# A change to a kernel

A Trainium2 kernel in raw Bass for eight cores. Each change is traced through the code before it is run; then its result is given, and at the end why.

## The inputs

From the reference program:

~~~python
D_MODEL = 1024
BATCH = 16
SEQ = 4096
DEPTH = 1
CHUNK = 64
Q_BLOCK = 128
FOX_HEADS = 8
FOX_HEAD_DIM = 64
FOX_WIDTH = FOX_HEADS * FOX_HEAD_DIM
RET_HEADS = 4
RET_HEAD_DIM = 128
RET_WIDTH = RET_HEADS * RET_HEAD_DIM
D_MIX = FOX_WIDTH + RET_WIDTH
SPLIT_SIZES = [FOX_WIDTH, FOX_WIDTH, FOX_WIDTH, FOX_WIDTH, FOX_HEADS, RET_WIDTH, RET_WIDTH, RET_WIDTH, RET_WIDTH]
D_IN = sum(SPLIT_SIZES)
ROPE_BASE = 10000.0
NORM_EPS = 1e-6
GN_EPS = 1e-5
def setup_inputs(seed: int = 0) -> dict:
    key = jax.random.key(seed)
    kx, kg1, kin, kfb, kout, kg2 = jax.random.split(key, 6)
    x = jax.random.normal(kx, (BATCH, SEQ, D_MODEL), jnp.float32)
    pre_norm_gain = 1.0 + 0.02 * jax.random.normal(kg1, (DEPTH, D_MODEL), jnp.float32)
    w_in = jax.random.normal(kin, (DEPTH, D_MODEL, D_IN), jnp.float32) * (D_MODEL ** -0.5)
    fox_forget_bias = jnp.linspace(1.0, 6.0, FOX_HEADS, dtype=jnp.float32)[None, :] + 0.01 * jax.random.normal(kfb, (DEPTH, FOX_HEADS), jnp.float32)
    w_out = jax.random.normal(kout, (DEPTH, D_MIX, D_MODEL), jnp.float32) * (D_MIX ** -0.5)
    post_norm_gain = 1.0 + 0.02 * jax.random.normal(kg2, (DEPTH, D_MODEL), jnp.float32)
    return {"x": x, "pre_norm_gain": pre_norm_gain, "w_in": w_in, "fox_forget_bias": fox_forget_bias, "w_out": w_out, "post_norm_gain": post_norm_gain}
~~~

## The kernel

This version passes the check below. Parts that the changes do not touch are left out, as marked.

~~~python
import math
from contextlib import ExitStack
import numpy as np
import ml_dtypes
import concourse.bass as bass
import concourse.mybir as mybir
from concourse.bass_utils import run_bass_kernel_spmd
F32 = mybir.dt.float32
BF16 = mybir.dt.bfloat16
ALU = mybir.AluOpType
AF = mybir.ActivationFunctionType
D_MODEL = 1024
D_IN = 4104
FOX_HEADS = 8
RET_HEADS = 4
NORM_EPS = 1e-6
GN_EPS = 1e-5
N_CORES = 8
N_PT = 2
N_VS = 5
VS_AHEAD = 2
COL = {"fq": 0, "fk": 512, "fv": 1024, "fz": 1536, "ff": 2048, "rq": 2056, "rk": 2568, "rv": 3080, "rz": 3592}
def bcast_ap(ap, dims):
    return bass.AP(tensor=ap.tensor, offset=ap.offset, ap=[list(d) for d in dims])
def make_consts(seq_len):
    lg = np.log1p(-np.exp(np.linspace(math.log(1.0 / 32), math.log(1.0 / 512), RET_HEADS))).astype(np.float32)
    lg64 = lg.astype(np.float64)
    ident = np.eye(128, dtype=np.float32).astype(ml_dtypes.bfloat16)
    s_idx = np.arange(128)[:, None]
    t_idx = np.arange(128)[None, :]
    maskneg = np.where(s_idx <= t_idx, 0.0, -30000.0).astype(np.float32).astype(ml_dtypes.bfloat16)
    triu = (s_idx <= t_idx).astype(np.float32)
    j = np.arange(128)[:, None].astype(np.float64)
    i = np.arange(128)[None, :].astype(np.float64)
    seen = (i // 64) >= (j // 64)
    dT = np.zeros((128, RET_HEADS, 128), np.float32)
    for h in range(RET_HEADS):
        dT[:, h, :] = np.where(seen, np.exp(lg64[h] * (np.abs(i - j) - 128.0 + j - i)), 0.0).astype(np.float32)
    il = np.arange(128, dtype=np.float64)
    kdec = np.stack([np.exp(lg64[h] * (127.0 - il)) * (128.0 ** -0.5) for h in range(RET_HEADS)], 1).astype(np.float32)
    epsg = np.stack([GN_EPS * np.exp(-2.0 * lg64[h] * (il + 1.0)) for h in range(RET_HEADS)], 1).astype(np.float32)
    g128 = np.tile(np.exp(lg64 * 128.0).astype(np.float32)[None, :], (128, 1))
    rdec = np.ascontiguousarray(np.concatenate([kdec, epsg, g128], axis=1))
    half = 64
    inv = (1.0 / (10000.0 ** (np.arange(half, dtype=np.float32) / half))).astype(np.float32)
    ang = np.arange(seq_len, dtype=np.float32)[:, None] * inv[None, :]
    cossin = np.concatenate([np.cos(ang), np.sin(ang)], axis=1).astype(np.float32)
    return dict(ident=ident, maskneg=maskneg, triu=triu, dT=dT.reshape(128, RET_HEADS * 128), rdec=rdec, cossin=cossin)
class Groups:
    def __init__(self, NSEQ, NT):
        self.NP = NT // 2
        self.n_pairs = NSEQ * self.NP
        self.first = []
        self.of = []
        for p in range(self.n_pairs):
            self.first.append(len(self.of))
            for hp in range(4):
                for jj in range(p % self.NP + 1):
                    self.of.append((p, hp, jj))
        self.first.append(len(self.of))
        self.n = len(self.of)
    def number(self, p, hp, jj):
        return self.first[p] + hp * (p % self.NP + 1) + jj
    def is_last(self, k):
        p, hp, jj = self.of[k]
        return jj == p % self.NP
TAKER = {"xt": "uT", "ff": "f_add", "cumsum": "csum", "rq": "rot_q", "rk": "rot_k", "rv": "rvs", "rz": "gate_r", "rt": "rT",
         "sc": "Sd", "kv": "st", "ro": "oret", "fqk0": "fqk0_out", "fqk1": "fqk1_out", "fqk2": "fqk2_out", "fqk3": "fqk3_out",
         "fv": "fv_out", "fz": "gate_f", "mt": "mixT", "out0": "og0", "out1": "og1"}
def make_plan(NSEQ, NT):
    gr = Groups(NSEQ, NT)
    TP = gr.n_pairs
# ... lines 73 to 89 left out
    def flush(limit):
        now = sorted((d for d in late if d[0] <= limit), key=lambda d: d[0])
        late[:] = [d for d in late if d[0] > limit]
        for due, entry in now:
            plan.append(entry)
    for it in range(TP + 3):
        A = it if it < TP else None
        B = it - 1 if 0 <= it - 1 < TP else None
        C = it - 2 if 0 <= it - 2 < TP else None
        D = it - 3 if 0 <= it - 3 < TP else None
        units = []
        def one(cost, stage, g, *after):
            units.append((cost, [(stage, g, 0)], after))
        def two(stage, g, *after):
            units.append((0.86, [(stage, g, 0)], ()))
            units.append((0.86, [(stage, g, 1)], after))
        def other(*entries):
            units.append((0.0, [], [(0, x) for x in entries]))
        def rotated(x, stage, g):
            two(stage, g, (1, ("rot_" + x, g, 0)), (1, ("radd_" + x, g, 0)))
        def ret_out(g):
            one(0.5, "ro", g, (0, ("oret", g, 0)), (1, ("bn", g, 0)), (2, ("stb", g, 0)), (2, ("gr", g, 0)), (4, ("gn", g, 0)))
        def output(half, g):
            after = [(1, ("osq%d" % half, g, 0)), (1, ("og%d" % half, g, 0))]
            if half == 1:
                after += [(2, ("post", g, 0)), (3, ("store", g, 0))]
                if g + 1 < 2 * TP:
                    after.append((3, ("reload", g + 1, 0)))
            two("out%d" % half, g, *after)
        if A is not None:
            other(("load", 2 * A, 0))
        if D == 0:
            other(("reload", 0, 0))
        if B is not None:
            a, b = 2 * B, 2 * B + 1
            one(0.5, "ff", B, (0, ("f_add", B, 0)), (1, ("lf", B, 0)))
            rotated("q", "rq", a)
        if C is not None:
            two("fz", 2 * C, (1, ("tanh_f", 2 * C, 0)), (1, ("gate_f", 2 * C, 0)))
        if A is not None:
            other(("square", 2 * A, 0))
        if B is not None:
            rotated("k", "rk", a)
        if A is not None:
            other(("xn", 2 * A, 0))
        if C is not None:
            two("fz", 2 * C + 1, (1, ("tanh_f", 2 * C + 1, 0)), (1, ("gate_f", 2 * C + 1, 0)))
        if D is not None:
            one(0.44, "mt", 2 * D, (0, ("mixT", 2 * D, 0)))
        if B is not None:
            two("rv", a, (1, ("rvs", a, 0)))
            one(0.63, "cumsum", B, (0, ("csum", B, 0)))
        if D is not None:
            output(0, 2 * D)
        if A is not None:
            one(0.44, "xt", 2 * A, (0, ("uT", 2 * A, 0)))
            other(("load", 2 * A + 1, 0))
        if B is not None:
            one(0.44, "rt", a, (0, ("rT", a, 0)))
        if D is not None:
            output(1, 2 * D)
        if B is not None:
            two("rz", a, (1, ("tanh_r", a, 0)), (1, ("gate_r", a, 0)))
            one(0.22, "sc", a, (0, ("Sd", a, 0)))
        if D is not None:
            one(0.44, "mt", 2 * D + 1, (0, ("mixT", 2 * D + 1, 0)))
        if B is not None:
            one(0.22, "kv", a, (0, ("st", a, 0)))
            rotated("q", "rq", b)
            ret_out(a)
        if D is not None:
            output(0, 2 * D + 1)
        if B is not None:
            rotated("k", "rk", b)
        if D is not None:
            output(1, 2 * D + 1)
        if A is not None:
            other(("square", 2 * A + 1, 0))
        if B is not None:
            two("rv", b, (1, ("rvs", b, 0)))
        if A is not None:
            other(("xn", 2 * A + 1, 0))
        if B is not None:
            one(0.44, "rt", b, (0, ("rT", b, 0)))
            two("fqk0", B, (1, ("fqk0_out", B, 0)))
            one(0.22, "sc", b, (0, ("Sd", b, 0)))
            two("fqk1", B, (1, ("fqk1_out", B, 0)))
            one(0.22, "kv", b, (0, ("st", b, 0)))
            two("rz", b, (1, ("tanh_r", b, 0)), (1, ("gate_r", b, 0)))
            ret_out(b)
        if A is not None:
            one(0.44, "xt", 2 * A + 1, (0, ("uT", 2 * A + 1, 0)))
        if B is not None:
            two("fqk2", B, (1, ("fqk2_out", B, 0)))
            two("fqk3", B, (1, ("fqk3_out", B, 0)))
            two("fv", a, (1, ("fv_out", a, 0)))
            two("fv", b, (1, ("fv_out", b, 0)))
        n = gr.first[C + 1] - gr.first[C] if C is not None else (2 if it == TP + 2 else 0)
        total = sum(u[0] for u in units)
        early = min(n, 2)
        rest = n - early
        spent, given = 0.0, 0
        for cost, pe, after in units:
            if cost > 0.0 and early > 0:
                for _ in range(early if C is None else 1):
                    att_step(C)
                    early -= 1
            else:
                while early == 0 and given < rest and (given + 0.5) / rest * total <= spent:
                    att_step(C)
                    given += 1
            plan.extend(pe)
            spent += cost
            for delay, entry in after:
                late.append((clock["unit"] + delay, entry))
            flush(clock["unit"])
# ... lines 206 to 220 left out
        for stage, g, part in plan:
# ... lines 222 to 229 left out
def build_nc(NSEQ, NT):
    nc = bass.Bass("TRN2", target_bir_lowering=False, dynamic_dma_scratch_size=4096)
    NTOK = NSEQ * NT * 128
    SEQL = NT * 128
    NG = NSEQ * NT
    assert NT % 2 == 0
    x_d = nc.dram_tensor("x", [NTOK, D_MODEL], F32, kind="ExternalInput").ap()
    win_d = nc.dram_tensor("w_in", [D_MODEL, D_IN], F32, kind="ExternalInput").ap()
    wout_d = nc.dram_tensor("w_out", [D_MODEL, D_MODEL], F32, kind="ExternalInput").ap()
    g1t_d = nc.dram_tensor("g1t", [128, 8], F32, kind="ExternalInput").ap()
    g2_d = nc.dram_tensor("g2", [1, D_MODEL], F32, kind="ExternalInput").ap()
    fb_d = nc.dram_tensor("fb", [1, FOX_HEADS], F32, kind="ExternalInput").ap()
    ident_d = nc.dram_tensor("ident", [128, 128], BF16, kind="ExternalInput").ap()
    mask_d = nc.dram_tensor("maskneg", [128, 128], BF16, kind="ExternalInput").ap()
    triu_d = nc.dram_tensor("triu", [128, 128], F32, kind="ExternalInput").ap()
    dT_d = nc.dram_tensor("dT", [128, 512], F32, kind="ExternalInput").ap()
    rdec_d = nc.dram_tensor("rdec", [128, 12], F32, kind="ExternalInput").ap()
    cs_d = nc.dram_tensor("cossin", [SEQL, 128], F32, kind="ExternalInput").ap()
    y_d = nc.dram_tensor("y", [NTOK, D_MODEL], F32, kind="ExternalOutput").ap()
# ... lines 249 to 251 left out
    NP = gr.NP
    th_no = {}
    for stage, g, part in plan:
        if stage in ("tanh_r", "tanh_f"):
            th_no[stage, g] = len(th_no) + 1
    es = ExitStack()
    def sb(name, shape, dt):
        return es.enter_context(nc.sbuf_tensor(name, shape, dt))
    def ps(name, shape, dt):
        return es.enter_context(nc.psum_tensor(name, shape, dt))
    def sem(name):
        return es.enter_context(nc.semaphore(name))
    with es:
        W = sb("W", [128, 8, D_IN], BF16)
        WO = sb("WO", [128, 8, D_MODEL], BF16)
        KT = sb("KT", [128, 4, SEQL], BF16)
        VA = sb("VA", [128, NT, FOX_HEADS, 65], BF16)
# ... lines 269 to 273 left out
        xin = sb("xin", [128, 1024], F32)
        xres = sb("xres", [128, 1024], F32)
        o_sb = sb("o_sb", [128, 1024], F32)
        xn = sb("xn", [128, 1024], BF16)
        uT = [sb(f"uT{k}", [128, 8, 256], BF16) for k in range(2)]
        QT = [sb(f"QT{k}", [128, 4, 256], BF16) for k in range(2)]
# ... lines 280 to 285 left out
        rv = sb("rv", [128, 512], BF16)
# ... lines 287 to 291 left out
        PT = sb("PT", [128, N_PT, 2, 512], BF16)
        VS = sb("VS", [128, N_VS, 2, 2, 65], BF16)
# ... lines 294 to 300 left out
        cst = sb("cst", [128, 2, 128], F32)
        ss = sb("ss", [128, 4], F32)
        so = sb("so", [128, 4], F32)
        sp4 = sb("sp4", [128, 8], F32)
        fx = sb("fx", [128, 2, 8], F32)
# ... lines 306 to 308 left out
        orec = sb("orec", [128, 4], F32)
        negh = sb("negh", [128, 4], F32)
        bn = sb("bn", [128, 4, 8], F32)
        pj = [ps(f"pj{i}", [128, 512], F32) for i in range(2)]
        pS = [ps(f"pS{i}", [128, 2, 512], F32) for i in range(2)]
        pO = [ps(f"pO{i}", [128, 512], F32) for i in range(2)]
        const_in = sem("const_in")
        w_in_sem = [sem(f"w_in{k}") for k in range(8)]
        w_out_sem = sem("w_out_in")
        x_in = sem("x_in")
        cs_in = [sem(f"cs_in{k}") for k in range(2)]
        xres_in = sem("xres_in")
        y_out = sem("y_out")
        pool_init = sem("pool_init")
        pj_full = [sem(f"pj_full{k}") for k in range(2)]
        pj_taken = [sem(f"pj_taken{k}") for k in range(2)]
        s_full = sem("s_full")
        pt_full = sem("pt_full")
        vs_full = sem("vs_full")
        pv_done = sem("pv_done")
        o_taken = sem("o_taken")
        mulf_done = sem("mulf_done")
        sq_done = sem("sq_done")
        xn_done = sem("xn_done")
        lf_done = sem("lf_done")
        aw_done = sem("aw_done")
        w_done = sem("w_done")
        radd_done = sem("radd_done")
        th_done = sem("th_done")
        st_ready = sem("st_ready")
# ... lines 339 to 341 left out
        osq_done = sem("osq_done")
        add_done = sem("add_done")
        dve_own = sem("dve_own")
        act_own = sem("act_own")
        pool_own = sem("pool_own")
        def bank16(b):
            return pj[b][:, :].bitcast(BF16).rearrange("p (a b) -> p a b", a=8)
        def wait_full(e, stage, g):
            b, n = ring[stage, g]
            e.wait_ge(pj_full[b], n)
            return pj[b], b
        def wait_taken(e, stage, g):
            b, n = ring[stage, g]
            e.wait_ge(pj_taken[b], n)
        def sp_program(e):
# ... lines 357 to 360 left out
            e.dma_start(out=rdec[:, :], in_=rdec_d[:, :]).then_inc(const_in, 16)
            e.dma_start(out=g1t[:, :], in_=g1t_d[:, :]).then_inc(const_in, 16)
            e.dma_start(out=g2t[:, :], in_=bcast_ap(g2_d, [[0, 128], [1, D_MODEL]])).then_inc(const_in, 16)
            e.dma_start(out=fbt[:, :], in_=bcast_ap(fb_d, [[0, 128], [1, FOX_HEADS]])).then_inc(const_in, 16)
            for stage, g, part in plan:
                if stage == "load":
                    i = g % NT
                    if g > 0:
                        e.wait_ge(xn_done, g)
                    e.dma_start(out=xin[:, :], in_=x_d[g * 128:(g + 1) * 128, :]).then_inc(x_in, 16)
                    if g > 1:
                        e.wait_ge(radd_done, 2 * (g - 1))
                    e.dma_start(out=cst[:, g % 2, :], in_=cs_d[i * 128:(i + 1) * 128, :]).then_inc(cs_in[g % 2], 16)
                elif stage == "reload":
                    if g > 0:
                        e.wait_ge(y_out, 16 * g)
                    e.dma_start(out=xres[:, :], in_=x_d[g * 128:(g + 1) * 128, :]).then_inc(xres_in, 16)
                elif stage == "store":
                    e.wait_ge(add_done, g + 1)
                    e.dma_start(out=y_d[g * 128:(g + 1) * 128, :], in_=xres[:, :]).then_inc(y_out, 16)
            e.wait_ge(y_out, 16 * NG)
        def pe_program(e):
            e.wait_ge(const_in, 16 * 8)
            def claim(stage, g):
                b, n = ring[stage, g]
                if n > 1:
                    e.wait_ge(pj_taken[b], n - 1)
                return b
            def transposes(stage, g, src):
                b = claim(stage, g)
                for c in range(8):
                    t = e.transpose(out=bank16(b)[:, c, :], in_=src[:, c * 128:(c + 1) * 128], identity=ident[:, :])
                t.then_inc(pj_full[b], 1)
            def project(stage, g, half):
                b, n = ring[stage, g]
                if half == 0:
                    claim(stage, g)
                for kc in range(4 * half, 4 * half + 4):
                    m = e.matmul(pj[b][:, :], lhsT=uT[(g // 2) % 2][:, kc, (g % 2) * 128:(g % 2 + 1) * 128],
                                 rhs=W[:, kc, COL[stage]:COL[stage] + 512], start=(kc == 0), stop=(kc == 7))
                if half == 1:
                    m.then_inc(pj_full[b], 1)
            def scores(k):
                p, hp, jj = gr.of[k]
# ... lines 405 to 410 left out
                for x in range(2):
                    lo = 128 if diag and x == 1 else 0
                    for hh in range(2):
                        m = e.matmul(pS[k % 2][:, hh, x * 256:x * 256 + 256 - lo], lhsT=KT[hh * 64:(hh + 1) * 64, hp, (j0 + x) * 128:(j0 + x + 1) * 128],
                                     rhs=QT[p % 2][hh * 64:(hh + 1) * 64, hp, lo:256], start=(x == 0), stop=(x == 1 and not diag), skip_group_check=True)
                if diag:
                    for x in range(2):
# ... lines 418 to 421 left out
            def values(k):
# ... lines 423 to 429 left out
                for x in range(2):
                    for r in range(2):
                        if diag and x == 1 and r == 0:
                            continue
                        c0 = x * 256 + r * 128 - (128 if diag and x == 1 else 0)
                        for hh in range(2):
                            o = (2 * r + hh) * 65
                            m = e.matmul(pO[n % 2][:, o:o + 65], lhsT=PT[:, k % N_PT, hh, c0:c0 + 128], rhs=VS[:, k % N_VS, x, hh, :],
                                         start=(jj == 0 and x == 0 and r == 0 and hh == 0), stop=(diag and x == 1 and hh == 1), skip_group_check=True)
                m.then_inc(pv_done, 1)
            for stage, g, part in plan:
                if stage == "xt":
                    e.wait_ge(xn_done, g + 1)
                    transposes(stage, g, xn)
                elif stage in ("rq", "rk", "rv", "rz", "fv", "fz"):
                    project(stage, g, part)
                elif stage == "ff":
                    b = claim(stage, g)
                    wait_taken(e, "xt", 2 * g + 1)
                    for r in range(2):
                        for kc in range(8):
                            if g == 0 and r == 0:
                                e.wait_ge(w_in_sem[kc], 64)
                            m = e.matmul(pj[b][:, r * 8:r * 8 + 8], lhsT=uT[g % 2][:, kc, r * 128:(r + 1) * 128],
                                         rhs=W[:, kc, COL["ff"]:COL["ff"] + 8], start=(kc == 0), stop=(kc == 7))
                    m.then_inc(pj_full[b], 1)
                elif stage in ("fqk0", "fqk1", "fqk2", "fqk3"):
                    c = int(stage[3])
                    b, n = ring[stage, g]
                    if part == 0:
                        claim(stage, g)
                    c0 = COL["fq" if c < 2 else "fk"] + ((c % 2) * 2 + part) * 128
                    for kc in range(8):
                        m = e.matmul(pj[b][:, part * 256:(part + 1) * 256], lhsT=W[:, kc, c0:c0 + 128], rhs=uT[g % 2][:, kc, :],
                                     start=(kc == 0), stop=(kc == 7))
                    if part == 1:
                        m.then_inc(pj_full[b], 1)
                elif stage == "cumsum":
# ... lines 468 to 483 left out
                elif stage == "kv":
                    b = claim(stage, g)
                    wait_taken(e, "rv", g)
                    for h in range(4):
                        m = e.matmul(pj[b][:, h * 128:(h + 1) * 128], lhsT=qk[:, 512 + h * 128:512 + (h + 1) * 128],
# ... lines 489 to 507 left out
                elif stage in ("out0", "out1"):
                    half = int(stage[3])
                    b, n = ring[stage, g]
                    if part == 0:
                        claim(stage, g)
                        wait_taken(e, "mt", g)
                        if g == 0:
                            e.wait_ge(w_out_sem, 128)
                    for kc in range(4 * part, 4 * part + 4):
                        m = e.matmul(pj[b][:, :], lhsT=mixT[:, kc, :], rhs=WO[:, kc, half * 512:(half + 1) * 512],
# ... lines 518 to 520 left out
        def act_program(e):
            own = 0
            for stage, g, part in plan:
                if stage == "square":
                    e.wait_ge(x_in, 16 * (g + 1))
                    if g > 0:
                        wait_full(e, "xt", g - 1)
                    e.activation(out=xn[:, :], in_=xin[:, :], func=AF.Square, accum_out=ss[:, 0:1]).then_inc(sq_done, 1)
                elif stage == "lf":
                    wait_taken(e, "ff", g)
                    if g > 0:
                        wait_full(e, "cumsum", g - 1)
# ... lines 533 to 540 left out
                elif stage == "tanh_r":
                    if g > 0:
                        e.wait_ge(gn_done, g)
                    bank, b = wait_full(e, "rz", g)
                    e.activation(out=gret[:, :], in_=bank[:, :], func=AF.Tanh, scale=0.5).then_inc(th_done, 1)
                elif stage == "tanh_f":
                    if g > 1:
                        e.wait_ge(mulf_done, 4 * (g // 2))
                    bank, b = wait_full(e, "fz", g)
                    e.activation(out=gfox[:, g % 2, :], in_=bank[:, :], func=AF.Tanh, scale=0.5).then_inc(th_done, 1)
                elif stage == "oret":
# ... lines 552 to 555 left out
                elif stage == "fv_out":
                    p = g // 2
                    bank, b = wait_full(e, "fv", g)
                    if g == 0:
                        e.wait_ge(pool_init, 1)
                    if p % NP == 0 and p > 0:
                        e.wait_ge(vs_full, gr.number(p - 1, 3, 0) + 1)
                    e.activation(out=VA[:, g % NT, :, 0:64], in_=bank[:, :].rearrange("p (h d) -> p h d", h=FOX_HEADS),
                                 func=AF.Copy).then_inc(pj_taken[b], 1)
                elif stage == "att" and g < gr.n:
                    e.wait_ge(s_full, g + 1)
                    n = 384 if gr.is_last(g) else 512
                    e.activation(out=PT[:, g % N_PT, :, 0:n], in_=pS[g % 2][:, :, 0:n], func=AF.Exp, scale=0.125).then_inc(pt_full, 1)
                elif stage in ("osq0", "osq1"):
                    half = int(stage[3])
                    if half == 0 and g > 0:
                        e.wait_ge(add_done, g)
                    bank, b = wait_full(e, "out%d" % half, g)
                    e.activation(out=o_sb[:, half * 512:(half + 1) * 512], in_=bank[:, :], func=AF.Square,
                                 accum_out=so[:, half:half + 1]).then_inc(osq_done, 1)
        def dve_program(e):
            own = {"n": 0}
            def mark(ins):
                own["n"] += 1
                return ins.then_inc(dve_own, 1)
            def settle():
                e.wait_ge(dve_own, own["n"])
            def rotary(stage, g, no):
                e.wait_ge(cs_in[g % 2], 16 * (g // 2 + 1))
                if no > 1:
                    e.wait_ge(radd_done, no - 1)
                bank, b = wait_full(e, stage, g)
                x = bank[:, :].rearrange("p (a d) -> p a d", a=8)
                cosv = bcast_ap(cst[:, g % 2, 0:1], [[256, 128], [0, 8], [1, 64]])
                sinv = bcast_ap(cst[:, g % 2, 64:65], [[256, 128], [0, 8], [1, 64]])
                e.tensor_tensor(out=t_cos[:, :].rearrange("p (a d) -> p a d", a=8), in0=x, in1=cosv, op=ALU.mult)
                e.tensor_tensor(out=t_sin[:, :].rearrange("p (a d) -> p a d", a=8), in0=x, in1=sinv, op=ALU.mult).then_inc(pj_taken[b], 1)
            e.wait_ge(const_in, 16 * 8)
            e.wait_ge(pool_init, 1)
            for stage, g, part in plan:
                if stage == "uT":
                    bank, b = wait_full(e, "xt", g)
                    for c in range(8):
                        t = e.tensor_scalar(out=uT[(g // 2) % 2][:, c, (g % 2) * 128:(g % 2 + 1) * 128], in0=bank16(b)[:, c, :],
                                            scalar1=g1t[:, c:c + 1], scalar2=None, op0=ALU.mult)
                    t.then_inc(pj_taken[b], 1)
                elif stage == "f_add":
                    if g > 0:
                        e.wait_ge(lf_done, g)
                    bank, b = wait_full(e, "ff", g)
                    e.tensor_tensor(out=fx[:, :, :], in0=bank[:, 0:16].rearrange("p (r h) -> p r h", r=2),
                                    in1=bcast_ap(fbt[:, 0:1], [[FOX_HEADS, 128], [0, 2], [1, FOX_HEADS]]), op=ALU.add).then_inc(pj_taken[b], 1)
                elif stage == "csum":
                    i0 = (2 * g) % NT
                    c0, c1 = g % 2, (g + 1) % 2
                    if i0 == 0:
                        mark(e.memset(carry[:, c0, :], 0.0))
                    if g > 0:
                        e.wait_ge(aw_done, g)
                    settle()
                    bank, b = wait_full(e, "cumsum", g)
                    e.tensor_tensor(out=a_all[:, i0, :], in0=bank[:, 0:8], in1=carry[:, c0, :], op=ALU.add)
                    mark(e.tensor_tensor(out=aref[:, :], in0=bank[:, 16:24], in1=carry[:, c0, :], op=ALU.add))
                    settle()
                    mark(e.tensor_tensor(out=a_all[:, i0 + 1, :], in0=bank[:, 8:16], in1=aref[:, :], op=ALU.add))
                    e.tensor_tensor(out=carry[:, c1, :], in0=bank[:, 24:32], in1=aref[:, :], op=ALU.add).then_inc(pj_taken[b], 1)
                elif stage == "aw":
                    i0 = (2 * g) % NT
# ... lines 624 to 633 left out
                elif stage == "rvs":
                    if g > 0:
                        wait_full(e, "ro", g - 1)
                    bank, b = wait_full(e, "rv", g)
                    e.tensor_tensor(out=rv[:, :].rearrange("p (h d) -> p h d", h=4), in0=bank[:, :].rearrange("p (h d) -> p h d", h=4),
                                    in1=bcast_ap(rdec[:, 0:1], [[12, 128], [1, 4], [0, 128]]), op=ALU.mult).then_inc(pj_taken[b], 1)
                elif stage == "rT":
                    bank, b = wait_full(e, "rt", g)
                    e.tensor_copy(out=rqkT[:, :, :], in_=bank16(b)).then_inc(pj_taken[b], 1)
                elif stage == "Sd":
                    bank, b = wait_full(e, "sc", g)
                    e.tensor_tensor(out=Sd[:, :, :], in0=bank[:, :].rearrange("p (h d) -> p h d", h=4), in1=dT[:, :, :], op=ALU.mult).then_inc(pj_taken[b], 1)
                elif stage == "st":
                    e.wait_ge(st_ready, g + 1)
                    bank, b = wait_full(e, "kv", g)
                    e.tensor_tensor(out=st_f[:, :, :], in0=bank[:, :].rearrange("p (h d) -> p h d", h=4), in1=st_f[:, :, :], op=ALU.add).then_inc(pj_taken[b], 1)
                elif stage == "gate_r":
                    e.wait_ge(th_done, th_no["tanh_r", g])
                    bank, b = wait_full(e, "rz", g)
                    e.scalar_tensor_tensor(out=gret[:, :], in0=gret[:, :], scalar=1.0, in1=bank[:, :], op0=ALU.add, op1=ALU.mult).then_inc(pj_taken[b], 1)
                elif stage == "gate_f":
                    e.wait_ge(th_done, th_no["tanh_f", g])
                    bank, b = wait_full(e, "fz", g)
                    e.scalar_tensor_tensor(out=gfox[:, g % 2, :], in0=gfox[:, g % 2, :], scalar=1.0, in1=bank[:, :], op0=ALU.add, op1=ALU.mult).then_inc(pj_taken[b], 1)
                elif stage == "bn":
                    if g > 0:
# ... lines 660 to 686 left out
                elif stage == "nrm":
# ... lines 688 to 695 left out
                    e.tensor_tensor(out=o_fox[:, :, :].rearrange("p r (h d) -> p (r h) d", h=2),
                                    in0=bcast_ap(pO[g % 2][:, 0:1], [[512, 128], [65, 4], [1, 64]]),
                                    in1=bcast_ap(orec[:, 0:1], [[4, 128], [1, 4], [0, 64]]), op=ALU.mult).then_inc(o_taken, 1)
                elif stage == "mixT":
                    bank, b = wait_full(e, "mt", g)
                    e.tensor_scalar(out=mixT[:, :, :], in0=bank16(b), scalar1=0.5, scalar2=None, op0=ALU.mult).then_inc(pj_taken[b], 1)
                elif stage in ("og0", "og1"):
                    half = int(stage[2])
                    e.wait_ge(osq_done, 2 * g + half + 1)
                    bank, b = wait_full(e, "out%d" % half, g)
                    e.tensor_tensor(out=o_sb[:, half * 512:(half + 1) * 512], in0=bank[:, :], in1=g2t[:, half * 512:(half + 1) * 512],
                                    op=ALU.mult).then_inc(pj_taken[b], 1)
        def pool_program(e):
            own = {"n": 0}
            def mark(ins):
                own["n"] += 1
                return ins.then_inc(pool_own, 1)
            def settle():
                e.wait_ge(pool_own, own["n"])
            def reset_state():
                e.memset(st_f[:, :, :].rearrange("p a b -> p (a b)"), 0.0)
                e.memset(st_b[:, :, :].rearrange("p a b -> p (a b)"), 0.0).then_inc(st_ready, 1)
            def rotate(col0, stage, g):
                wait_taken(e, stage, g)
                c = t_cos[:, :].rearrange("p (h m d) -> p h m d", h=4, m=2)
                s = t_sin[:, :].rearrange("p (h m d) -> p h m d", h=4, m=2)
                o = qk[:, col0:col0 + 512].rearrange("p (h m d) -> p h m d", h=4, m=2)
                if g > 0:
                    wait_full(e, "kv", g - 1)
                e.tensor_tensor(out=o[:, :, 0, :], in0=c[:, :, 0, :], in1=s[:, :, 1, :], op=ALU.subtract)
                e.tensor_tensor(out=o[:, :, 1, :], in0=s[:, :, 0, :], in1=c[:, :, 1, :], op=ALU.add).then_inc(radd_done, 1)
            e.memset(negh[:, :], -0.5)
            e.memset(VA[:, :, :, 64:65].rearrange("p a b c -> p (a b) c"), 1.0).then_inc(pool_init, 1)
            reset_state()
            for kc in range(8):
                for pc in range(4):
                    c0 = pc * 1026
                    e.dma_start(out=W[:, kc, c0:c0 + 1026], in_=win_d[kc * 128:(kc + 1) * 128, c0:c0 + 1026],
                                max_dma_last_dim=4104).then_inc(w_in_sem[kc], 16)
            for kc in range(8):
                e.dma_start(out=WO[:, kc, :], in_=wout_d[kc * 128:(kc + 1) * 128, :], max_dma_last_dim=4096).then_inc(w_out_sem, 16)
            e.wait_ge(const_in, 16 * 8)
            e.wait_ge(pool_init, 1)
            for stage, g, part in plan:
                if stage == "xn":
                    e.wait_ge(sq_done, g + 1)
                    mark(e.tensor_scalar(out=ss[:, 1:2], in0=ss[:, 0:1], scalar1=1.0 / D_MODEL, scalar2=NORM_EPS, op0=ALU.mult, op1=ALU.add))
                    settle()
                    mark(e.tensor_tensor(out=ss[:, 2:3], in0=ss[:, 1:2], in1=negh[:, 0:1], op=ALU.pow))
                    settle()
                    e.tensor_scalar(out=xn[:, :], in0=xin[:, :], scalar1=ss[:, 2:3], scalar2=None, op0=ALU.mult).then_inc(xn_done, 1)
                elif stage == "radd_q":
                    rotate(0, "rq", g)
                elif stage == "radd_k":
                    rotate(512, "rk", g)
                elif stage == "stb":
                    wait_taken(e, "kv", g)
                    wait_full(e, "ro", g)
                    e.wait_ge(st_ready, g + 1)
                    if g == NG - 1:
                        continue
                    if g % NT == NT - 1:
                        reset_state()
                        continue
                    mark(e.tensor_copy(out=st_b[:, :, :], in_=st_f[:, :, :]))
                    settle()
                    e.tensor_tensor(out=st_f[:, :, :], in0=st_f[:, :, :], in1=bcast_ap(rdec[:, 8:9], [[12, 128], [1, 4], [0, 128]]),
                                    op=ALU.mult).then_inc(st_ready, 1)
                elif stage == "gr":
                    e.wait_ge(bn_done, g + 1)
                    mark(e.tensor_tensor(out=sp4[:, 0:4], in0=bn[:, :, 7:8].rearrange("p h o -> p (h o)"), in1=rdec[:, 4:8], op=ALU.add))
                    settle()
                    mark(e.tensor_tensor(out=sp4[:, 4:8], in0=sp4[:, 0:4], in1=negh[:, :], op=ALU.pow))
                    wait_taken(e, "rz", g)
                    settle()
                    e.tensor_tensor(out=gret[:, :].rearrange("p (h d) -> p h d", h=4), in0=gret[:, :].rearrange("p (h d) -> p h d", h=4),
                                    in1=bcast_ap(sp4[:, 4:5], [[8, 128], [1, 4], [0, 128]]), op=ALU.mult).then_inc(gr_done, 1)
                elif stage == "vs":
                    p, hp, jj = gr.of[g]
                    if g == gr.first[p]:
                        e.wait_ge(w_done, p + 1)
                    if gr.is_last(g) and hp == 0:
                        for r in range(2):
                            wait_taken(e, "fv", 2 * p + r)
                    if g >= N_VS:
                        e.wait_ge(pv_done, g - N_VS + 1)
                    e.tensor_tensor(out=VS[:, g % N_VS, :, :, :], in0=VA[:, 2 * jj:2 * jj + 2, 2 * hp:2 * hp + 2, :],
                                    in1=bcast_ap(w[:, 2 * jj, 2 * hp:2 * hp + 1], [[NT * 8, 128], [8, 2], [1, 2], [0, 65]]),
                                    op=ALU.mult).then_inc(vs_full, 1)
                elif stage == "nrm":
                    p, hp = g // 4, g % 4
                    m0 = (2 * p) % 4
                    e.wait_ge(o_taken, g + 1)
                    if hp == 0:
                        wait_taken(e, "fz", 2 * p + 1)
                        if p >= 2:
                            wait_full(e, "mt", 2 * (p - 2) + 1)
                    e.tensor_tensor(out=mixed[:, m0:m0 + 2, hp * 128:(hp + 1) * 128], in0=o_fox[:, :, :],
                                    in1=gfox[:, :, hp * 128:(hp + 1) * 128], op=ALU.mult).then_inc(mulf_done, 1)
                elif stage == "post":
                    e.wait_ge(osq_done, 2 * g + 2)
                    mark(e.tensor_tensor(out=so[:, 2:3], in0=so[:, 0:1], in1=so[:, 1:2], op=ALU.add))
                    settle()
                    mark(e.tensor_scalar(out=so[:, 3:4], in0=so[:, 2:3], scalar1=1.0 / D_MODEL, scalar2=NORM_EPS, op0=ALU.mult, op1=ALU.add))
                    settle()
                    mark(e.tensor_tensor(out=so[:, 2:3], in0=so[:, 3:4], in1=negh[:, 0:1], op=ALU.pow))
                    settle()
                    wait_taken(e, "out0", g)
                    wait_taken(e, "out1", g)
                    e.wait_ge(xres_in, 16 * (g + 1))
                    mark(e.tensor_scalar(out=o_sb[:, :], in0=o_sb[:, :], scalar1=so[:, 2:3], scalar2=None, op0=ALU.mult))
                    settle()
                    e.tensor_tensor(out=xres[:, :], in0=o_sb[:, :], in1=xres[:, :], op=ALU.add).then_inc(add_done, 1)
        block = es.enter_context(nc.Block())
        @block.sync
        def _(e):
            sp_program(e)
        @block.tensor
        def _(e):
            pe_program(e)
        @block.scalar
        def _(e):
            act_program(e)
        @block.vector
        def _(e):
            dve_program(e)
        @block.gpsimd
        def _(e):
            pool_program(e)
    return nc
def kernel(x, pre_norm_gain, w_in, fox_forget_bias, w_out, post_norm_gain):
    x = np.asarray(x, np.float32)
    B, SEQ, D = x.shape
    NSEQ = B // N_CORES
    NT = SEQ // 128
# ... lines 831 to 833 left out
        w_in=np.ascontiguousarray(np.asarray(w_in, np.float32)[0]),
# ... lines 835 to 849 left out
~~~

## The check

Each version is built for the chip and then run in the instruction-level simulator with its race detector on. The run must end, and the outputs must be finite and agree with the reference within bounds. A version can fail by a data race, a semaphore race, a deadlock, NaN or inf, wrong values, a read of memory that it has not written, or a refusal by the build. The simulator fills memory that was never written with NaN and refuses most reads of bytes that still belong to an earlier tile.

## Change 1, to the kernel above

~~~diff
--- before.py
+++ after.py
@@ -20,6 +20,7 @@
 N_VS = 5
 VS_AHEAD = 2
 COL = {"fq": 0, "fk": 512, "fv": 1024, "fz": 1536, "ff": 2048, "rq": 2056, "rk": 2568, "rv": 3080, "rz": 3592}
+W_ORDER = ["rq", "rk", "rv", "rz", "fq", "fk", "fv", "fz"]
 def bcast_ap(ap, dims):
     return bass.AP(tensor=ap.tensor, offset=ap.offset, ap=[list(d) for d in dims])
 def make_consts(seq_len):
@@ -112,7 +113,7 @@
         def output(half, g):
             after = [(1, ("osq%d" % half, g, 0)), (1, ("og%d" % half, g, 0))]
             if half == 1:
-                after += [(2, ("post", g, 0)), (3, ("store", g, 0))]
+                after += [(2, ("orstd", g, 0)), (3, ("post", g, 0)), (3, ("store", g, 0))]
                 if g + 1 < 2 * TP:
                     after.append((3, ("reload", g + 1, 0)))
             two("out%d" % half, g, *after)
@@ -127,7 +128,7 @@
         if C is not None:
             two("fz", 2 * C, (1, ("tanh_f", 2 * C, 0)), (1, ("gate_f", 2 * C, 0)))
         if A is not None:
-            other(("square", 2 * A, 0))
+            other(("square", 2 * A, 0), ("rstd", 2 * A, 0))
         if B is not None:
             rotated("k", "rk", a)
         if A is not None:
@@ -164,7 +165,7 @@
         if D is not None:
             output(1, 2 * D + 1)
         if A is not None:
-            other(("square", 2 * A + 1, 0))
+            other(("square", 2 * A + 1, 0), ("rstd", 2 * A + 1, 0))
         if B is not None:
             two("rv", b, (1, ("rvs", b, 0)))
         if A is not None:
@@ -313,7 +314,7 @@
         pS = [ps(f"pS{i}", [128, 2, 512], F32) for i in range(2)]
         pO = [ps(f"pO{i}", [128, 512], F32) for i in range(2)]
         const_in = sem("const_in")
-        w_in_sem = [sem(f"w_in{k}") for k in range(8)]
+        w_in = {c: sem("w_in_" + c) for c in W_ORDER}
         w_out_sem = sem("w_out_in")
         x_in = sem("x_in")
         cs_in = [sem(f"cs_in{k}") for k in range(2)]
@@ -329,6 +330,8 @@
         o_taken = sem("o_taken")
         mulf_done = sem("mulf_done")
         sq_done = sem("sq_done")
+        rstd_done = sem("rstd_done")
+        orstd_done = sem("orstd_done")
         xn_done = sem("xn_done")
         lf_done = sem("lf_done")
         aw_done = sem("aw_done")
@@ -373,11 +376,11 @@
                     e.dma_start(out=cst[:, g % 2, :], in_=cs_d[i * 128:(i + 1) * 128, :]).then_inc(cs_in[g % 2], 16)
                 elif stage == "reload":
                     if g > 0:
-                        e.wait_ge(y_out, 16 * g)
+                        e.wait_ge(add_done, g)
                     e.dma_start(out=xres[:, :], in_=x_d[g * 128:(g + 1) * 128, :]).then_inc(xres_in, 16)
                 elif stage == "store":
                     e.wait_ge(add_done, g + 1)
-                    e.dma_start(out=y_d[g * 128:(g + 1) * 128, :], in_=xres[:, :]).then_inc(y_out, 16)
+                    e.dma_start(out=y_d[g * 128:(g + 1) * 128, :], in_=o_sb[:, :]).then_inc(y_out, 16)
             e.wait_ge(y_out, 16 * NG)
         def pe_program(e):
             e.wait_ge(const_in, 16 * 8)
@@ -395,6 +398,8 @@
                 b, n = ring[stage, g]
                 if half == 0:
                     claim(stage, g)
+                    if g < 2:
+                        e.wait_ge(w_in[stage], 128)
                 for kc in range(4 * half, 4 * half + 4):
                     m = e.matmul(pj[b][:, :], lhsT=uT[(g // 2) % 2][:, kc, (g % 2) * 128:(g % 2 + 1) * 128],
                                  rhs=W[:, kc, COL[stage]:COL[stage] + 512], start=(kc == 0), stop=(kc == 7))
@@ -446,10 +451,10 @@
                 elif stage == "ff":
                     b = claim(stage, g)
                     wait_taken(e, "xt", 2 * g + 1)
+                    if g == 0:
+                        e.wait_ge(w_in["rq"], 128)
                     for r in range(2):
                         for kc in range(8):
-                            if g == 0 and r == 0:
-                                e.wait_ge(w_in_sem[kc], 64)
                             m = e.matmul(pj[b][:, r * 8:r * 8 + 8], lhsT=uT[g % 2][:, kc, r * 128:(r + 1) * 128],
                                          rhs=W[:, kc, COL["ff"]:COL["ff"] + 8], start=(kc == 0), stop=(kc == 7))
                     m.then_inc(pj_full[b], 1)
@@ -458,6 +463,8 @@
                     b, n = ring[stage, g]
                     if part == 0:
                         claim(stage, g)
+                        if g == 0:
+                            e.wait_ge(w_in["fq" if c < 2 else "fk"], 128)
                     c0 = COL["fq" if c < 2 else "fk"] + ((c % 2) * 2 + part) * 128
                     for kc in range(8):
                         m = e.matmul(pj[b][:, part * 256:(part + 1) * 256], lhsT=W[:, kc, c0:c0 + 128], rhs=uT[g % 2][:, kc, :],
@@ -569,7 +576,7 @@
                 elif stage in ("osq0", "osq1"):
                     half = int(stage[3])
                     if half == 0 and g > 0:
-                        e.wait_ge(add_done, g)
+                        e.wait_ge(y_out, 16 * g)
                     bank, b = wait_full(e, "out%d" % half, g)
                     e.activation(out=o_sb[:, half * 512:(half + 1) * 512], in_=bank[:, :], func=AF.Square,
                                  accum_out=so[:, half:half + 1]).then_inc(osq_done, 1)
@@ -593,7 +600,17 @@
             e.wait_ge(const_in, 16 * 8)
             e.wait_ge(pool_init, 1)
             for stage, g, part in plan:
-                if stage == "uT":
+                if stage == "xn":
+                    e.wait_ge(rstd_done, g + 1)
+                    e.tensor_scalar(out=xn[:, :], in0=xin[:, :], scalar1=ss[:, 2:3], scalar2=None, op0=ALU.mult).then_inc(xn_done, 1)
+                elif stage == "post":
+                    e.wait_ge(orstd_done, g + 1)
+                    e.wait_ge(xres_in, 16 * (g + 1))
+                    wait_taken(e, "out0", g)
+                    wait_taken(e, "out1", g)
+                    e.scalar_tensor_tensor(out=o_sb[:, :], in0=o_sb[:, :], scalar=so[:, 2:3], in1=xres[:, :], op0=ALU.mult,
+                                           op1=ALU.add).then_inc(add_done, 1)
+                elif stage == "uT":
                     bank, b = wait_full(e, "xt", g)
                     for c in range(8):
                         t = e.tensor_scalar(out=uT[(g // 2) % 2][:, c, (g % 2) * 128:(g % 2 + 1) * 128], in0=bank16(b)[:, c, :],
@@ -724,26 +741,30 @@
                     wait_full(e, "kv", g - 1)
                 e.tensor_tensor(out=o[:, :, 0, :], in0=c[:, :, 0, :], in1=s[:, :, 1, :], op=ALU.subtract)
                 e.tensor_tensor(out=o[:, :, 1, :], in0=s[:, :, 0, :], in1=c[:, :, 1, :], op=ALU.add).then_inc(radd_done, 1)
+            def load_weights(chunks):
+                for c in chunks:
+                    lo = COL["ff"] if c == "rq" else COL[c]
+                    hi = COL[c] + 512
+                    for kc in range(8):
+                        e.dma_start(out=W[:, kc, lo:hi], in_=win_d[kc * 128:(kc + 1) * 128, lo:hi]).then_inc(w_in[c], 16)
             e.memset(negh[:, :], -0.5)
             e.memset(VA[:, :, :, 64:65].rearrange("p a b c -> p (a b) c"), 1.0).then_inc(pool_init, 1)
             reset_state()
-            for kc in range(8):
-                for pc in range(4):
-                    c0 = pc * 1026
-                    e.dma_start(out=W[:, kc, c0:c0 + 1026], in_=win_d[kc * 128:(kc + 1) * 128, c0:c0 + 1026],
-                                max_dma_last_dim=4104).then_inc(w_in_sem[kc], 16)
-            for kc in range(8):
-                e.dma_start(out=WO[:, kc, :], in_=wout_d[kc * 128:(kc + 1) * 128, :], max_dma_last_dim=4096).then_inc(w_out_sem, 16)
+            load_weights(W_ORDER[0:2])
             e.wait_ge(const_in, 16 * 8)
             e.wait_ge(pool_init, 1)
             for stage, g, part in plan:
-                if stage == "xn":
+                if stage == "rstd":
                     e.wait_ge(sq_done, g + 1)
                     mark(e.tensor_scalar(out=ss[:, 1:2], in0=ss[:, 0:1], scalar1=1.0 / D_MODEL, scalar2=NORM_EPS, op0=ALU.mult, op1=ALU.add))
                     settle()
-                    mark(e.tensor_tensor(out=ss[:, 2:3], in0=ss[:, 1:2], in1=negh[:, 0:1], op=ALU.pow))
-                    settle()
-                    e.tensor_scalar(out=xn[:, :], in0=xin[:, :], scalar1=ss[:, 2:3], scalar2=None, op0=ALU.mult).then_inc(xn_done, 1)
+                    e.tensor_tensor(out=ss[:, 2:3], in0=ss[:, 1:2], in1=negh[:, 0:1], op=ALU.pow).then_inc(rstd_done, 1)
+                    if g == 0:
+                        load_weights(W_ORDER[2:5])
+                    elif g == 1:
+                        load_weights(W_ORDER[5:8])
+                        for kc in range(8):
+                            e.dma_start(out=WO[:, kc, :], in_=wout_d[kc * 128:(kc + 1) * 128, :], max_dma_last_dim=4096).then_inc(w_out_sem, 16)
                 elif stage == "radd_q":
                     rotate(0, "rq", g)
                 elif stage == "radd_k":
@@ -792,20 +813,13 @@
                             wait_full(e, "mt", 2 * (p - 2) + 1)
                     e.tensor_tensor(out=mixed[:, m0:m0 + 2, hp * 128:(hp + 1) * 128], in0=o_fox[:, :, :],
                                     in1=gfox[:, :, hp * 128:(hp + 1) * 128], op=ALU.mult).then_inc(mulf_done, 1)
-                elif stage == "post":
+                elif stage == "orstd":
                     e.wait_ge(osq_done, 2 * g + 2)
                     mark(e.tensor_tensor(out=so[:, 2:3], in0=so[:, 0:1], in1=so[:, 1:2], op=ALU.add))
                     settle()
                     mark(e.tensor_scalar(out=so[:, 3:4], in0=so[:, 2:3], scalar1=1.0 / D_MODEL, scalar2=NORM_EPS, op0=ALU.mult, op1=ALU.add))
                     settle()
-                    mark(e.tensor_tensor(out=so[:, 2:3], in0=so[:, 3:4], in1=negh[:, 0:1], op=ALU.pow))
-                    settle()
-                    wait_taken(e, "out0", g)
-                    wait_taken(e, "out1", g)
-                    e.wait_ge(xres_in, 16 * (g + 1))
-                    mark(e.tensor_scalar(out=o_sb[:, :], in0=o_sb[:, :], scalar1=so[:, 2:3], scalar2=None, op0=ALU.mult))
-                    settle()
-                    e.tensor_tensor(out=xres[:, :], in0=o_sb[:, :], in1=xres[:, :], op=ALU.add).then_inc(add_done, 1)
+                    e.tensor_tensor(out=so[:, 2:3], in0=so[:, 3:4], in1=negh[:, 0:1], op=ALU.pow).then_inc(orstd_done, 1)
         block = es.enter_context(nc.Block())
         @block.sync
         def _(e):
~~~

### Trace

**1. The diff, hunk by hunk.**
- `W_ORDER` is new: eight chunk names.
- Plan: `orstd` is due at +2, `post` moves from +2 to +3, and `rstd` is added right after each `square`.
- Semaphores: `w_in` becomes a dict of eight, and `rstd_done` and `orstd_done` are new.
- SP: `reload` waits `add_done >= g`, and `store` reads `o_sb` instead of `xres`.
- PE: `project`, `ff` and `fqk*` wait on chunk semaphores at 128.
- ACT: `osq0` waits `y_out >= 16*g`.
- DVE: it gains `xn` and `post`.
- Pool: the weight DMAs are cut by column chunk and issued in three batches. `xn` shrinks to `rstd`, and `post` shrinks to `orstd`.

**2. Do the chunks cover W?** `lo = COL["ff"] if c == "rq" else COL[c]` and `hi = COL[c] + 512` give:
- rq 2048–2568, rk 2568–3080, rv 3080–3592, rz 3592–4104;
- fq 0–512, fk 512–1024, fv 1024–1536, fz 1536–2048.

Together these are 0–4104 with no overlap and no gap. The `ff` columns 2048–2056 lie in the rq chunk, which is what `e.wait_ge(w_in["rq"], 128)` names.

**3. Are the weight waits full counts?** Each chunk has eight DMAs of 16, so 128. The Trainium skill's DMA page says only the full increment shows that data landed, and that a shared semaphore is unsafe at partial counts. Every wait here is for the full 128, and no other DMA increments that semaphore.

First uses:
- `project` waits in half 0 for g 0 and 1, so tile 0 of rq, rk, rv, rz, fv and fz is covered. Half 1 follows in the same PE program.
- `fqk0` and `fqk1` use columns fq + (0..3)*128 and wait fq; `fqk2` and `fqk3` wait fk, all at g == 0.
- `out0` at g 0 waits `w_out_sem` 128, which is eight DMAs of 16.

Later g's follow in PE order.

**4. Is each batch issued before PE can block Pool?** In iteration 0 only A exists: load 0, square 0, rstd 0, xn 0, xt 0, load 1, square 1, rstd 1, xn 1, xt 1. `rstd` 0 issues rv, rz, fq; `rstd` 1 issues fk, fv, fz and WO. `rstd` 0 needs `sq_done >= 1`, which needs x only. `rstd` 1 needs square 1, hence x_in 32, hence `xn_done >= 1` from DVE and the xt 0 bank full from PE. The xt transposes use no weights. Projections begin at iteration 1, so no cycle passes through the weights.

**5. Are the DMAs legal?** They are issued from Pool and cast F32 to BF16, which the DMA page allows there only. The `max_dma_last_dim` argument is gone for rows of 2080 or 2048 bytes. The default is not printed and the Trainium skill does not say what it is, so this stays a small uncertainty.

**6. The xn path.** Pool writes `ss[:, 2:3]` and increments `rstd_done`; DVE waits `rstd_done >= g + 1`. ACT's junk write to `xn` by Square precedes `sq_done`, which Pool awaited, so DVE's write comes after it. PE's read of the old `xn` is covered by `wait_full(e, "xt", g - 1)` in `square`. The xin load for g+1 waits `xn_done >= g + 1`, now incremented by DVE's read.

Could Square g+1 overwrite `ss[:, 0:1]`, or rstd g+1 overwrite `ss[:, 1:3]`, too soon? Square g+1 waits x_in 16*(g+2), whose load followed `xn_done` g+1, which followed `rstd_done` g+1. Both are ordered. Inside `rstd` the first write is marked and settled before the pow reads it. The pow itself is unmarked, but no later Pool instruction reads its result, and the next writer of those columns comes through the chain above.

**7. The post path.** DVE reads `o_sb`, which its own og0 and og1 wrote. The DVE pipeline does not make that read safe (the VectorE page says a semaphore is needed), but `wait_taken(e, "out0", g)` and `wait_taken(e, "out1", g)` wait on the increments of those very instructions. `so[:, 2:3]` comes through `orstd_done >= g + 1`, and `xres` through `xres_in >= 16*(g+1)`. The op reads two SBUF tensors starting at partition 0 and a [128,1] F32 scalar, and writes in place at identical positions, which is legal on DVE.

**8. Buffer reuse for `o_sb`, `xres`, `so`.** With g = 1:
- `osq0` 1 waits `y_out >= 16`, so store 0 has finished reading `o_sb`. Store 0 followed `add_done >= 1`. `osq1` 1 follows on ACT, and og0/og1 follow `osq_done`.
- `reload` 1 waits `add_done >= 1`, so post 0 has read `xres`. The store no longer reads it, so dropping the y_out wait exposes nothing.
- `so[:, 0:2]` is overwritten by osq of tile 1 after y_out 16, hence after post 0 and after orstd 0. `so[:, 2:4]` is rewritten by orstd 1 after `osq_done >= 4`, hence after post 0 read its scalar.

In orstd, column 2 is written, settled, read into column 3, settled, then rewritten by the pow: each step is ordered.

**9. Can waits on `y_out` or `xres_in` be met by different increments?** Store g needs `add_done` g+1, which needs osq g, which waited 16*g, so at most one store is in flight. Reload g+1 follows post g, which saw xres_in 16*(g+1), so there too only one is in flight. `cs_in` is not touched.

**10. Deadlock through plan order?** `osq0` g waits for store g-1. The tightest case is the last iteration, where only D remains. With out1 of tile 2D ending at unit u, post, store and reload are due at u+3. The next units are mt at u+1 and out0 at u+2 and u+3, so `osq0` is due at u+4. Store therefore stands before it. `orstd` at +2 precedes `post` at +3, and `post` is appended before `store`, so a stable sort keeps that order. In a middle iteration rz, sc, mt, kv, rq and ro also lie between. `rstd` stands directly after `square` and before `xn`. Every new wait names an entry earlier in the plan. Lines 206 to 229 are left out, so the treatment of new stage names there is unseen; the printed `TAKER` needs no entry for them, since they take no bank.

**11. Removed waits.** `w_in_sem` has no printed user left. The old Pool waits for out0, out1 and xres_in moved to DVE together with the reads they guard. Two semaphores are added.

**12. Weighing.** No fault was found. The riskiest new access is the store of `o_sb` against the next tile's Square into `o_sb`, closed by `e.wait_ge(y_out, 16 * g)` in `osq0`. What remains open is the default DMA splitting and the unseen lines. The forecast is a pass.

Verdict before the run: it passes the check (chance of passing: 88 in 100).

### Result

The version deadlocked.

~~~text
DeadlockException: Deadlock detected!
simulate(): machine quiescent with 5 timeline(s) still parked — deadlock:
  Core 0: ACT waits for SP, SP waits for PL, PL waits for ACT.
  Core 0: ACT is stuck at I-28497 (EventSemaphore, just before kernel.py:581): y_out (Sem114) is 0 and must be >= 16. SP I-85 (DMACopy, kernel.py:383) would add 16, but comes 3 instructions after I-82, where SP is stuck; 63 more instructions would add to it.
  Core 0: SP is stuck at I-82 (EventSemaphore, just before kernel.py:376): radd_done (Sem133) is 11 and must be >= 12. PL I-38049 (TensorTensor, kernel.py:743) would add 1, but comes 3 instructions after I-38046, where PL is stuck; 116 more instructions would add to it.
  Core 0: PL is stuck at I-38046 (EventSemaphore, just before kernel.py:742): pj_taken1 (Sem119) is 37 and must be >= 38. ACT I-28520 (Activation, kernel.py:570) would add 1, but comes 23 instructions after I-28497, where ACT is stuck; 506 more instructions would add to it.
  Core 0: DVE is stuck at I-32385 (EventSemaphore, just before kernel.py:723): osq_done (Sem139) is 2 and must be >= 3. ACT I-28499 (Activation, kernel.py:581) would add 1, but comes 2 instructions after I-28497, where ACT is stuck; 125 more instructions would add to it.
  Core 0: PE is stuck at I-1476 (EventSemaphore, just before kernel.py:524): pj_taken0 (Sem118) is 37 and must be >= 38. ACT I-28514 (Activation, kernel.py:562) would add 1, but comes 17 instructions after I-28497, where ACT is stuck; 506 more instructions would add to it.
~~~

## Trying a fix

ACT, at `osq0` of tile 1, waits for `y_out` 16, which store 0 supplies. SP stands before store 0 in load 7, waiting for `radd_done` 12; it is 11, so `radd_k` 5 is missing. Pool waits there for `rk` 5 to be taken. DVE does that in `rot_k` 5, but is held earlier, at `og0` 1, for `osq_done` 3 from ACT. The new `y_out` wait in `osq0` closes the ring. Step 10 compared store with `osq0` but overlooked the old wait in load 7, which names a later plan entry. A repair can put store 0 before that wait on SP. Moving the odd load behind `mt` 2D+1 does so and keeps the guards of `cst` and `o_sb`. Even loads already follow the preceding tile's store.

~~~diff
--- before.py
+++ after.py
@@ -145,5 +145,4 @@
         if A is not None:
             one(0.44, "xt", 2 * A, (0, ("uT", 2 * A, 0)))
-            other(("load", 2 * A + 1, 0))
         if B is not None:
             one(0.44, "rt", a, (0, ("rT", a, 0)))
@@ -155,4 +154,6 @@
         if D is not None:
             one(0.44, "mt", 2 * D + 1, (0, ("mixT", 2 * D + 1, 0)))
+        if A is not None:
+            other(("load", 2 * A + 1, 0))
         if B is not None:
             one(0.22, "kv", a, (0, ("st", a, 0)))
~~~

Store 2D is due three units after `out1`, at `sc`; the moved load follows `mt`, one unit later. It still precedes square 2A+1, and `xin` is sent before the `radd_done` wait. SP can then issue store 0, so `osq0` 1 and `rot_k` 5 proceed. No count or buffer changes. The risk is the unseen clock code, which likely advances once per unit, and a later race that the deadlock hid; both weigh little. Chance of passing: 88 in 100.

The patched version passed the check.

The pass confirms that store 0 behind load 7 was the fault; the patched version was not run on a chip. The patch cures it. The message closes its ring at ACT because it names an ACT instruction that would also add to `pj_taken1`; by `rotate` and `TAKER`, the count that Pool lacks is the one from DVE's `rot_k` 5, which ACT holds up through `og0` 1. The patch also moves the odd `xin` load behind `rt`, `out1`, `rz`, `sc` and `mt` in the plan. Giving the `cst` load its own plan entry after `radd_k` would leave the `xin` load where it was. "Three units" leans on the left-out clock lines, as the forecast partly says.

## Why change 1 failed

The deciding rule is that each engine runs its program in order, so a blocked wait holds everything behind it, a store that needs nothing from that wait included. It shows in the message's "comes 3 instructions after". Before the change, `osq0` of tile 1 waited `add_done`, which Pool's `post` of tile 0 gave without any store; of SP it needed only `xres_in` from `reload` 0, which stands before `load` 7. A chip would hang too (not run); the Trainium skill's page on debugging hangs lists unsatisfiable waits as a cause.

The trace in hindsight. Step 10 went wrong in taking this as enough: "Every new wait names an entry earlier in the plan." That is true of the new waits, but a wait also depends on everything its supplier must pass first. The step took the last iteration as the tightest, where A and B are absent and no `load` remains, and judged middle iterations only by the units that lie between store and `osq0`.

Step 9's "`cs_in` is not touched" left the `cst` load unexamined, although its wait gained a new dependent. Step 4 ran only iteration 0.

Walking SP's program through iteration 3 (A=3, B=2, C=1, D=0) would have shown it: `load` 7 wants 2*(7-1) = 12 rotations, while `rotated("k", "rk", b)` for tile 5 comes after `output(0, 2 * D + 1)`. Steps 6 to 8 on data order stand. Step 12 counts the `y_out` wait as closing the riskiest access, which holds for the data but not for progress.

To carry over. When a wait is moved onto another engine's output (here from `add_done` to the store's `y_out`), list every older wait that stands before that output in the same engine's program, check that nothing which supplies one of them stands behind the moved wait, directly or through another engine, and run an iteration in which all pipeline stages are live.
